# A change to a kernel

A Trainium2 kernel in raw Bass. Each change is traced through the code before it is run; then its result is given, and at the end why.

## The inputs

From the reference program:

~~~python
D_MODEL = 1024
BATCH = 1
SEQ = 2048
DEPTH = 1
DEC_BATCH = 1
DEC_SEQ = 32
PAST_LEN = 2048
CHUNK = 64
LEFT_CHUNKS = 8
BAND = (LEFT_CHUNKS + 1) * CHUNK
ATTN_WIDTH = D_MODEL // 2
N_HEADS = 8
HEAD_DIM = ATTN_WIDTH // N_HEADS
CONV_WIDTH = D_MODEL - ATTN_WIDTH
CONV_KERNEL = 31
REL_CLIP = 128
N_REL = 2 * REL_CLIP + 1
D_FF = -(-8 * D_MODEL // (3 * 256)) * 256
D_IN = 3 * ATTN_WIDTH + 2 * CONV_WIDTH
RMS_EPS = 1e-6
LN_EPS = 1e-5
NEG_INF = -1e30
kernel_name = "hymba_style_streaming_conformer_step"
_drawn_inputs = setup_inputs
def setup_inputs(seed: int = 0) -> dict:
    key = jax.random.key(seed)
    ks = jax.random.split(key, 20)
    f32 = jnp.float32
    nrm = lambda k, shape, scale: jax.random.normal(k, shape, f32) * scale
    w_past = min(LEFT_CHUNKS * CHUNK, PAST_LEN)
    return {
        "x_prompt": nrm(ks[0], (BATCH, SEQ, D_MODEL), 1.0),
        "x_sample": nrm(ks[1], (DEC_BATCH, DEC_SEQ, D_MODEL), 1.0),
        "cache_k": nrm(ks[2], (DEPTH, DEC_BATCH, w_past, N_HEADS, HEAD_DIM), 1.0),
        "cache_v": nrm(ks[3], (DEPTH, DEC_BATCH, w_past, N_HEADS, HEAD_DIM), 1.0),
        "state_conv": nrm(ks[4], (DEPTH, DEC_BATCH, CONV_KERNEL - 1, CONV_WIDTH), 1.0),
        "g_mix": 1.0 + nrm(ks[5], (DEPTH, D_MODEL), 0.02),
        "w_in": nrm(ks[6], (DEPTH, D_MODEL, D_IN), D_MODEL ** -0.5),
        "rel_table": nrm(ks[7], (DEPTH, N_HEADS, N_REL), 0.1),
        "w_dw": nrm(ks[8], (DEPTH, CONV_KERNEL, CONV_WIDTH), CONV_KERNEL ** -0.5),
        "b_dw": nrm(ks[9], (DEPTH, CONV_WIDTH), 0.02),
        "ln_g": 1.0 + nrm(ks[10], (DEPTH, CONV_WIDTH), 0.02),
        "ln_b": nrm(ks[11], (DEPTH, CONV_WIDTH), 0.02),
        "w_out": nrm(ks[12], (DEPTH, D_MODEL, D_MODEL), D_MODEL ** -0.5),
        "g_ffn": 1.0 + nrm(ks[13], (DEPTH, D_MODEL), 0.02),
        "w_gate": nrm(ks[14], (DEPTH, D_MODEL, D_FF), D_MODEL ** -0.5),
        "w_up": nrm(ks[15], (DEPTH, D_MODEL, D_FF), D_MODEL ** -0.5),
        "w_down": nrm(ks[16], (DEPTH, D_FF, D_MODEL), D_FF ** -0.5),
        "g_final": 1.0 + nrm(ks[17], (D_MODEL,), 0.02),
    }
def setup_inputs(seed=0):
    import zlib
    import numpy as np
    out = dict(_drawn_inputs(seed))
    spreads = {}
    factors = {'rel_table': 8.0,
     'b_dw': 3.404,
     'ln_g': 5.073,
     'ln_b': 6.289,
     'g_ffn': 3.922,
     'g_final': 2.865}
    for name, (base, spread) in spreads.items():
        noise = np.random.default_rng([zlib.crc32(name.encode()), seed]).standard_normal(out[name].shape)
        drawn = base * np.exp(spread * noise) if base else spread * noise
        out[name] = __import__('jax').numpy.asarray(drawn.astype(out[name].dtype))
    for name, factor in factors.items():
        out[name] = (out[name] * factor).astype(out[name].dtype)
    return out
~~~

## The kernel

This version passes the check below. Parts that the changes do not touch are left out, as marked.

~~~python
from contextlib import ExitStack
import concourse.bass as bass
from concourse import mybir
F32 = mybir.dt.float32
F32R = mybir.dt.float32r
ALU = mybir.AluOpType
ACT = mybir.ActivationFunctionType
AX_X = mybir.AxisListType.X
P = 128
D = 1024
KD = D // P
SEQ = 2048
TB = 512
NB = SEQ // TB
DEC = 32
W0 = TB + DEC
H = 8
HD = 64
AW = H * HD
FT = AW // P
CHUNK = 64
NPAIR = TB // P
BANDW = 640
FAR = 384
NEAR = BANDW - FAR
# ... lines 26 to 29 left out
F_CHUNKS = [8, 8, 6]
RMS_EPS = 1e-6
LN_EPS = 1e-5
NEG = -1e30
Q_SCALE = HD ** -0.5
U_IN, U_OUT = 20, 8
UNITS = U_IN + U_OUT + sum(2 * c + KD for c in F_CHUNKS)
C_GMIX, C_GFFN, C_GFIN = 0, 8, 16
C_BDW, C_LNG, C_LNB = 24, 28, 32
# ... lines 39 to 41 left out
C_ALL = C_PAST + FT * PAST
def unit_base(b, stage):
    u = UNITS * b
    if stage == "w_in":
        return u
    if stage == "w_out":
        return u + U_IN
    u += U_IN + U_OUT
    c = int(stage[-1])
    u += sum(2 * f + KD for f in F_CHUNKS[:c])
    return u if stage.startswith("gate_up") else u + 2 * F_CHUNKS[c]
def dve_evac_base(b, stage):
    return unit_base(b, stage) - (U_IN - 8) * (b + (stage != "w_in"))
def band_tiles(b, p):
    return [j for j in range(5) if b > 0 or p + j >= NPAIR]
def n_pairs(b):
    return NPAIR + (b == 0)
def build(nc, w_units, x_prompt, x_sample, cache_k, cache_v, consts, rel_near,
          y_prompt, y_sample, nk_prompt, nv_prompt, nc_prompt, nk_sample, nv_sample, nc_sample):
    ctx = ExitStack()
    with ctx:
        def sb(name, shape, dt=F32):
            return ctx.enter_context(nc.sbuf_tensor(name, shape, dt))
        def sem(name):
            return ctx.enter_context(nc.semaphore(name))
        x = sb("x", [P, KD, W0])
        kT = sb("kT", [P, FT, 2 * TB + DEC])
# ... lines 69 to 72 left out
        bias = sb("bias", [P, H, NEAR])
        cst = sb("cst", [P, C_ALL])
        rstd = sb("rstd", [P, W0])
        tmp = sb("tmp", [P, 2, W0])
        x_in = sb("x_in", [P, 2, D])
        ident = sb("ident", [P, P])
        ones_d = sb("ones_d", [P, P])
        ones_c = sb("ones_c", [P, P])
        mask_q = sb("mask_q", [P, P], F32R)
        mask_k = sb("mask_k", [P, CHUNK], F32R)
# ... lines 83 to 88 stand in the diff
        at = [0]
        def reserve(name, n_bytes):
            at[0] = -(-nc.sbuf_base // 32) * 32
            sb(name, [P, n_bytes // 4 + 16])
# ... lines 93 to 103 left out
        a_hi = place("a_hi", [P, KD, W0], F32R)
        a_lo = place("a_lo", [P, KD, W0], F32R)
        pT = place("pT", [P, 2, BANDW], start=base)
        k_st1 = place("k_st1", [P, 2 * TB + DEC], F32R)
        q_hi1 = place("q_hi1", [P, 640], F32R)
        q_lo1 = place("q_lo1", [P, 640], F32R)
# ... lines 110 to 115 left out
        q_hi = place("q_hi", [P, 640], F32R)
        q_lo = place("q_lo", [P, 640], F32R)
        k_st = place("k_st", [P, 2 * TB + DEC], F32R)
        k_of, q_hi_of, q_lo_of = [k_st, k_st1], [q_hi, q_hi1], [q_lo, q_lo1]
# ... lines 120 to 128 left out
        bank = [ctx.enter_context(nc.psum_tensor(f"bank{i}", [P, 512], F32)) for i in range(8)]
        t_bank = [bank[4], bank[5]]
        far_bank, near_bank = bank[4], bank[5]
        o_bank = [bank[6], bank[7]]
        io_bank = [[bank[4], bank[5]], [bank[6], bank[7]]]
        w_landed = [sem(f"w_landed{i}") for i in range(4)]
        w_high = sem("w_high")
        w_split = sem("w_split")
        unit_done = sem("unit_done")
        dve_freed = sem("dve_freed")
        act_freed = sem("act_freed")
        st_pe, st_act, st_dve = sem("st_pe"), sem("st_act"), sem("st_dve")
        setup_pool, setup_dve = sem("setup_pool"), sem("setup_dve")
        small_in, cache_in = sem("small_in"), sem("cache_in")
        x_landed = [sem(f"x_landed{i}") for i in range(NPAIR + 1)]
        io_turned, io_act, io_dve = sem("io_turned"), sem("io_act"), sem("io_dve")
# ... lines 145 to 157 stand in the diff
        out_landed = [sem(f"out_landed{i}") for i in range(NPAIR + 1)]
        cache_out = sem("cache_out")
        cache_turned_pe, cache_turned = sem("cache_turned_pe"), sem("cache_turned")
        block = ctx.enter_context(nc.Block())
        def parts(b):
            return [(0, TB, False)] + ([(TB, W0, True)] if b == 0 else [])
# ... lines 164 to 170 left out
        def width(b):
            return W0 if b == 0 else TB
# ... lines 173 to 175 left out
        def pairs_before(b):
            return H * sum(n_pairs(i) for i in range(b))
        def far_pairs(b):
            return [p for p in range(n_pairs(b)) if p == NPAIR or band_tiles(b, p)[0] < 3]
        def fars_before(b, h, p):
            return (H * sum(len(far_pairs(i)) for i in range(b)) + h * len(far_pairs(b))
                    + sum(f < p for f in far_pairs(b)))
# ... lines 183 to 186 left out
        def squares_base(b, part):
            return 20 * b + {"conv": 0, "w_out": FT, "down": FT + KD}[part]
        def low_base(b, part):
            return 3 * KD * b + {"w_in": 0, "w_out": KD, "gate_up": 2 * KD}[part]
# ... lines 191 to 203 left out
        def pair_slot(b, h, p):
            return (h * n_pairs(b) + p) % 2
        def head_tile(i, h):
            return slice(i + h // 2, i + h // 2 + 1) if isinstance(i, int) else bass.ds(i + h // 2, 1)
# ... lines 208 to 231 left out
        def _(pool):
# ... lines 233 to 247 left out
            def split(i, js=range(4), first=False):
                for j in js:
# ... lines 250 to 253 left out
                    pool.tensor_scalar(w_hi[:, j % 2, :], w_raw[:, j, :], 1.0, 1.0,
                                       ALU.mult, ALU.mult).then_inc(w_high, 1)
                    pool.wait_ge(w_high, i * 4 + (j + 1))
                    pool.tensor_tensor(w_lo[:, j % 2, :], w_raw[:, j, :], w_hi[:, j % 2, :].bitcast(F32),
                                       ALU.subtract).then_inc(w_split, 1)
            def low_operands(b, i, h):
                r0, r1, par = HD * (h % 2), HD * (1 - h % 2), h % 2
                w, k1 = (W0, 2 * TB + DEC) if b == 0 else (TB, 2 * TB)
                hp = head_tile(i, h)
                qh = q[r0:r0 + HD, hp, 0:w].rearrange("p a n -> p (a n)")
                high = q_hi_of[par][r0:r0 + HD, 0:w].bitcast(F32)
                pool.wait_ge(qk_high, i * 2 + (H * b + h + 1))
                pool.tensor_tensor(tick[r0:r0 + 32, 1:2], tick[r0:r0 + 32, 0:1], tick[r0:r0 + 32, 0:1], ALU.add)
                for o in (0, HD):
                    pool.tensor_tensor(q_lo_of[par][o:o + HD, 0:w], qh, high, ALU.subtract)
                pool.tensor_tensor(k_of[par][r1:r1 + HD, 0:k1],
                                   kT[r0:r0 + HD, hp, 0:k1].rearrange("p a n -> p (a n)"),
                                   k_of[par][r0:r0 + HD, 0:k1].bitcast(F32), ALU.subtract).then_inc(qk_low, 1)
            QUADS, IN_QUADS = UNITS // 4, U_IN // 4
            for b in range(NB):
                if b == 0:
# ... lines 275 to 283 stand in the diff
                    low_operands(b, i, 3)
                pool.wait_ge(qk_low, H * (b + 1))
# ... lines 286 to 289 left out
        def _(pe):
            pe.wait_ge(setup_pool, 1)
            stage_no = [0]
            def enter():
                if stage_no[0]:
                    pe.wait_ge(st_act, stage_no[0])
                    pe.wait_ge(st_dve, stage_no[0])
# ... lines 297 to 307 stand in the diff
                                wh = w_hi[:, j % 2, k * P:(k + 1) * P]
                                wl = w_lo[:, j % 2, k * P:(k + 1) * P]
                                if j == 0 and c0 == 0:
                                    pe.wait_ge(ready, ready_base + k + 1)
                                pe.matmul(out, wh, hi[:, k, c0:c1], start=(k == 0), stop=False)
                                pe.matmul(out, wh, lo[:, k, c0:c1], start=False, stop=False)
# ... lines 314 to 320 stand in the diff
                    last = pe.matmul((sample if s else main)[:, 0:c1 - c0], ones[:, :], rstd[:, c0:c1],
                                     start=True, stop=True)
                return last
# ... lines 324 to 333 left out
            for b in range(NB):
# ... lines 335 to 343 left out
                for t in range(n_pairs(b)):
                    n_tok = tokens(t)
                    pe.wait_ge(x_landed[t], 16 * (b + 1) if t < NPAIR else 16)
                    for half in range(2):
# ... lines 348 to 352 left out
                                                input_tile(t)[0:n_tok, k * P:(k + 1) * P],
                                                ident[0:n_tok, 0:n_tok])
# ... lines 355 to 363 stand in the diff
                        pe.wait_ge(v_turned, FT * b + t - 1)
                    for n in range(NPAIR):
                        last = pe.transpose(t_bank[t % 2][:, n * P:(n + 1) * P], probs[:, t, n * P:(n + 1) * P],
                                            ident[:, :])
# ... lines 368 to 386 stand in the diff
                        c0 = TB
                    else:
                        c0 = p * P
                        runs = []
                        for j in band_tiles(b, p):
# ... lines 392 to 397 left out
                    for bk, o0, o1, key in runs:
# ... lines 399 to 401 left out
                        last = pe.matmul(bank[bk][:, o0:o1], q_lo_of[par][:, c0:c0 + P], kk, start=False,
                                         stop=not masked)
                        if masked:
                            last = pe.matmul(bank[bk][:, 0:CHUNK], mask_q[:, :], mask_k[:, :],
                                             start=False, stop=True)
                    last.then_inc(scores, 1)
# ... lines 408 to 414 stand in the diff
                        if tiles:
                            pe.wait_ge(copied, n + 1)
                            for j, keys in tiles:
# ... lines 418 to 426 stand in the diff
                        pe.wait_ge(far_copied, i * (2 * len(far_pairs(b))) + (fars_before(b, h, p) + 2))
                    pe.wait_ge(near_copied, pair + 2)
                    for j, keys in far + near:
                        tile = phys(b, p + j) if p < NPAIR else NPAIR + j
                        last = pe.matmul(o_bank[h % 2][:, p * HD:(p + 1) * HD],
                                         pT[0:keys, pair_slot(b, h, p), j * P:(j + 1) * P],
                                         v[0:keys, tile, bass.ds(i * P + h * HD, HD)],
                                         start=(j, keys) == (far + near)[0], stop=(j, keys) == near[-1])
                    if p == npair - 1:
                        last.then_inc(pv_done, 1)
                def step(i, h, first=False, ending=False, last=False):
                    for p in range(npair):
                        if p + 2 < npair:
                            score(i, h, p + 2)
                        elif not last:
# ... lines 442 to 452 stand in the diff
                if b in CUT:
                    enter()
                    first, n_tok, n_t = (2 * TB, DEC, 1) if b == 0 else ((b % 2) * TB, P, NPAIR)
# ... lines 456 to 478 left out
                pe.wait_ge(sq_used, 2 + squares_base(b, "w_out") + KD)
                column_sum(b, ones_d, bank[6], bank[7]).then_inc(summed, 1)
# ... lines 481 to 483 left out
                pe.wait_ge(sq_used, 2 + squares_base(b, "down") + KD)
# ... lines 485 to 489 left out
                for t in range(n_pairs(b)):
                    n_tok = tokens(t)
                    for half in range(2):
                        pe.wait_ge(x_gained, KD * b + 4 * half + 4)
# ... lines 494 to 501 left out
        def _(act):
            stage_no = [0]
# ... lines 504 to 511 stand in the diff
                    act.wait_ge(st_dve, stage_no[0])
            def leave():
                act.drain().then_inc(st_act, 1)
                stage_no[0] += 1
# ... lines 516 to 519 left out
            def input_norms(b):
                junk = tmp[:, :, :].rearrange("p a n -> p (a n)")[:, 0:D]
                done = sum(n_pairs(i) for i in range(b))
                for t in range(n_pairs(b)):
                    n = tokens(t)
                    act.wait_ge(x_landed[t], 16 * (b + 1) if t < NPAIR else 16)
                    act.activation(junk[0:n, :], input_tile(t)[0:n, :], ACT.Square,
                                   accum_out=small[0:n, 24 + t:25 + t]).then_inc(act_chain, 1)
# ... lines 528 to 530 left out
                act.activation(small[:, 24:28], small[:, 24:28], ACT.Sqrt, bias=RMS_EPS,
                               scale=1.0 / D).then_inc(col_root, 1)
            fetch(0)
            for t in range(FT):
                act.wait_ge(cache_turned_pe, t + 1)
                act.activation(kT[:, t, TB:2 * TB], t_bank[t % 2][:, :], ACT.Copy).then_inc(cache_turned, 1)
# ... lines 537 to 542 left out
            for b in range(NB):
                for t in range(n_pairs(b)):
                    n_tok = tokens(t)
                    act.wait_ge(io_turned, 2 * n_io + 1)
                    act.activation(x[:, 0:4, t * P:t * P + n_tok],
                                   io_bank[n_io % 2][0][:, :].rearrange("p (k n) -> p k n", k=4)[:, :, 0:n_tok],
                                   ACT.Copy).then_inc(io_act, 1)
                    n_io += 1
                def split_high(part):
                    for k in range(KD):
                        act.wait_ge(scaled, (2 * b + (part == "gate_up")) * KD + k + 1)
                        act.activation(a_hi[:, k, 0:width(b)], tmp[:, k % 2, 0:width(b)],
                                       ACT.Copy).then_inc(high_ready, 1)
                def root(main, sample, eps):
                    for c0, c1, s in parts(b):
                        last = act.activation(rstd[:, c0:c1], (sample if s else main)[:, 0:c1 - c0], ACT.Sqrt,
                                              bias=eps)
                    last.then_inc(root_ready, 1)
                split_high("w_in")
                u0 = unit_base(b, "w_in")
                for c in range(FT):
                    act.wait_ge(unit_done, u0 + 2 * c + 2)
                    if c >= 2:
                        act.wait_ge(dve_freed, 4 + dve_evac_base(b, "w_in") + 2 * (c - 1))
                    for c0, c1, group in halves_of(b):
# ... lines 568 to 574 stand in the diff
                            src = bank[group + t][:, off:off + c1 - c0]
                            if n == 0:
                                last = act.activation(q[:, t, c0:c1], src, ACT.Copy, scale=Q_SCALE)
# ... lines 578 to 582 left out
                        last.then_inc(act_freed, 1)
                for t in range(FT):
                    act.wait_ge(v_turned_pe, FT * b + t + 1)
                    if b == 0:
                        act.activation(v[0:DEC, 2 * NPAIR, t * P:(t + 1) * P],
                                       bank[6 + t % 2][0:DEC, 0:P], ACT.Copy)
                    c = (b % 2) * NPAIR
# ... lines 590 to 595 stand in the diff
                    act.wait_ge(centred, FT * b + k + 1)
                    act.wait_ge(sq_used, squares_base(b, "conv") + k + 1)
                    for c0, c1, s in parts(b):
# ... lines 599 to 626 stand in the diff
                    else:
# ... lines 628 to 636 stand in the diff
                        act.wait_ge(far_turned, i * (2 * len(far_pairs(b))) + (fars_before(b, h, p) + 1))
# ... lines 638 to 643 stand in the diff
                        if p:
                            copy_far(i, h, p - 1)
                        elif not first:
# ... lines 647 to 654 stand in the diff
                if b in CUT:
                    enter()
                    n_tok, n_t = (DEC, 1) if b == 0 else (P, NPAIR)
                    nk, nv, ncv = (nk_sample, nv_sample, nc_sample) if b == 0 else (nk_prompt, nv_prompt, nc_prompt)
                    r0 = TB - DEC if b == 0 else 0
                    for t in range(n_t):
                        act.wait_ge(cache_turned_pe, cached + 1)
                        dst = rows[0:n_tok, t // 2, (t % 2) * AW:(t % 2 + 1) * AW]
                        act.activation(dst, t_bank[0][0:n_tok, :], ACT.Copy).then_inc(cache_turned, 1)
                        cached += 1
                        act.wait_ge(cache_turned, cached)
                        act.dma_start(nk[r0 + t * P:r0 + t * P + n_tok, :], dst).then_inc(cache_out, 16)
                    act.wait_ge(cache_turned_pe, cached + 1)
                    act.activation(rstd[0:PAST, 0:AW], t_bank[1][0:PAST, :], ACT.Copy).then_inc(cache_turned, 1)
                    cached += 1
                    act.wait_ge(cache_turned, cached)
                    act.dma_start(ncv, rstd[0:PAST, 0:AW]).then_inc(cache_out, 16)
                    if b == 0:
                        act.dma_start(nv[r0:r0 + DEC, :], v[0:DEC, 2 * NPAIR, :]).then_inc(cache_out, 16)
# ... lines 674 to 706 left out
                for c, nf in enumerate(F_CHUNKS):
                    u0 = unit_base(b, f"gate_up{c}")
# ... lines 709 to 733 left out
                for t in range(n_pairs(b)):
# ... lines 735 to 739 left out
                    act.activation(rows[0:n_tok, t % NPAIR, 0:512], io_bank[n_io % 2][0][0:n_tok, :], ACT.Copy,
                                   scale=small[0:n_tok, 32 + 2 * t:33 + 2 * t]).then_inc(io_act, 1)
# ... lines 742 to 749 left out
        def _(dve):
            stage_no = [0]
            made = [0]
            def link(ins, at=None, lag=0):
                ins.then_inc(chain, 1)
                made[0] += 1
                dve.wait_ge(chain, made[0] - lag if at is None else at + (made[0] - lag))
            def enter():
                if stage_no[0]:
                    dve.wait_ge(st_pe, stage_no[0])
                    dve.wait_ge(st_act, stage_no[0])
            def leave():
                dve.drain().then_inc(st_dve, 1)
                stage_no[0] += 1
# ... lines 764 to 769 stand in the diff
            dve.memset(small[:, 57:58], 0.0).then_inc(prod_low, 2)
            leave()
# ... lines 772 to 785 left out
            for b in range(NB):
# ... lines 787 to 829 left out
                def gate(c):
# ... lines 831 to 836 left out
                    last.then_inc(dve_freed, 2)
                def first_tap(c):
                    dve.tensor_scalar(y[:, c, 0:YWb], u[:, c, 0:YWb],
                                      cst[:, C_WDW + c * TAPS:C_WDW + c * TAPS + 1],
                                      cst[:, C_BDW + c:C_BDW + c + 1], ALU.mult, ALU.add).then_inc(chain, 1)
                    made[0] += 1
                def taps(c0, turn0, turn1):
                    n0 = made[0]
                    with dve.Fori(turn0, turn1) as i:
                        for s in range(6):
                            for c in range(2):
                                dve.wait_ge(chain, i * 12 + (n0 - 12 * turn0 + s * 2 + c - 1))
                                dve.scalar_tensor_tensor(
                                    out=y[:, c0 + c, 0:YWb], in0=u[:, c0 + c, bass.ds(i * 6 + (s + 1), YWb)],
                                    scalar=cst[:, bass.ds(i * 6 + (C_WDW + (c0 + c) * TAPS + s + 1), 1)],
                                    in1=y[:, c0 + c, 0:YWb], op0=ALU.mult, op1=ALU.add).then_inc(chain, 1)
                    made[0] += 12 * (turn1 - turn0)
                gate(0)
                gate(1)
# ... lines 856 to 863 stand in the diff
                dve.tensor_copy(tail[:, :, :], u[:, :, TB:TB + PAST])
                if b == 0:
# ... lines 866 to 870 left out
                def y_part(k, c0, c1, s):
                    return y[:, k, TB + PAST:TB + PAST + DEC] if s else y[:, k, c0:c1]
                for k in range(1, FT):
                    for c0, c1, s in parts(b):
                        last = dve.tensor_tensor(rstd[:, c0:c1], y_part(0, c0, c1, s) if k == 1 else rstd[:, c0:c1],
                                                 y_part(k, c0, c1, s), ALU.add)
                    if k < FT - 1:
# ... lines 878 to 887 stand in the diff
                    n1 = squares_base(b, part) + n
                    dve.wait_ge(sq_ready, at + (n1 + 1))
                    dve.wait_ge(sq_used, at + (n1 + 2))
# ... lines 891 to 934 stand in the diff
                    for j0, j1, keys in ([(3, 4, P), (4, 5, DEC)] if p == NPAIR else
                                         [(tile_parts(b, p)[1][0][0], 5, P)]):
                        last = dve.tensor_copy(pT[0:keys, slot, j0 * P:j1 * P],
                                               near_bank[0:keys, (j0 - 3) * P:(j1 - 3) * P])
                    last.then_inc(near_copied, 1)
                def take_output(i, h):
                    head, par = i * 2 + (H * b + h), h % 2
# ... lines 942 to 946 left out
                    dve.tensor_tensor(inverse[:, 0:NPAIR], sums[:, par, 0, 0:NPAIR], sums[:, par, 1, 0:NPAIR],
                                      ALU.add).then_inc(totals, 1)
                    dve.wait_ge(totals, i * 4 + (2 * (H * b + h) + 1))
                    if b == 0:
                        dve.reciprocal(inverse[0:DEC, NPAIR:], inverse[0:DEC, NPAIR:])
                    dve.reciprocal(inverse[:, 0:NPAIR], inverse[:, 0:NPAIR]).then_inc(totals, 1)
                    dve.wait_ge(totals, i * 4 + (2 * (H * b + h) + 2))
# ... lines 954 to 958 left out
                def step(i, h, first=False, ending=False, last=False):
                    made[0] = n0 + h * per_head
                    for p in range(npair):
# ... lines 962 to 964 left out
                        elif not first:
                            copy_near(i, h - 1, npair - 2 + p)
# ... lines 967 to 972 stand in the diff
                take_output(H // 2 - 2, 3)
                made[0] = n0 + H * per_head
                leave()
                if b in CUT:
                    enter()
# ... lines 978 to 983 left out
                def add_residual(stage, part=None):
                    u0 = unit_base(b, stage)
                    if part:
                        link(dve.memset(rstd[:, 0:w], 0.0))
                    with dve.Fori(0, 2) as i:
                        for j in range(4):
                            dve.wait_ge(unit_done, i * 4 + (u0 + j + 1))
# ... lines 991 to 993 left out
                            last.then_inc(dve_freed, 1)
# ... lines 995 to 1000 left out
                for c, nf in enumerate(F_CHUNKS):
                    u0 = unit_base(b, f"gate_up{c}")
                    with dve.Fori(0, nf // 2) as i:
                        for j in range(2):
                            dve.wait_ge(gate_ready, i * 2 + (gate_base(b, c) + j + 1))
                            dve.wait_ge(unit_done, i * 4 + (u0 + 2 * j + 2))
# ... lines 1007 to 1009 left out
                            last.then_inc(dve_freed, 2)
                            dve.wait_ge(prod_high, i * 2 + (prod_base(b, c) + j + 1))
                            f = bass.ds(i * 2 + j, 1)
                            dve.tensor_tensor(act_lo[:, f, 0:w].rearrange("p a n -> p (a n)"), tmp[:, j, 0:w],
                                              act_hi[:, f, 0:w].rearrange("p a n -> p (a n)").bitcast(F32),
                                              ALU.subtract).then_inc(prod_low, 1)
# ... lines 1016 to 1019 left out
                dve.reciprocal(small[:, 32:40], small[:, 32:40]).then_inc(out_rstd, 1)
# ... lines 1021 to 1023 left out
                for t in range(n_pairs(b)):
                    n_tok = tokens(t)
                    if t == NPAIR:
                        dve.wait_ge(out_landed[0], 16 * (b + 1))
                    dve.wait_ge(io_turned, 2 * n_io + 2)
                    dve.tensor_scalar(rows[0:n_tok, t % NPAIR, 512:D], io_bank[n_io % 2][1][0:n_tok, :],
# ... lines 1030 to 1036 stand in the diff
    from concourse.bass_utils import run_bass_kernel_spmd
    nc = bacc.Bacc("TRN2", target_bir_lowering=False, num_devices=1)
    a = {k: np.asarray(v_) for k, v_ in inputs.items()}
    def unit(w, n, k0=0, kt=KD):
        t = w[k0 * P:(k0 + kt) * P, n * P:(n + 1) * P].reshape(kt, P, P).transpose(1, 0, 2).reshape(P, kt * P)
# ... lines 1042 to 1044 left out
    w_in, w_out, w_g, w_u, w_d = (a[n][0] for n in ("w_in", "w_out", "w_gate", "w_up", "w_down"))
# ... lines 1046 to 1086 left out
~~~

## The check

Each version is built for the chip and then run in the instruction-level simulator with its race detector on. The run must end, and the outputs must be finite and agree with the reference within bounds. A version can fail by a data race, a semaphore race, a deadlock, NaN or inf, wrong values, a read of memory that it has not written, or a refusal by the build. The simulator fills memory that was never written with NaN and refuses most reads of bytes that still belong to an earlier tile. The race detector takes semaphore waits and drains, with what follows from them, as order. Queue order serves between TensorE's matmuls and transposes, except in the row-tile case below; on another engine it does not order a compute instruction's write after an earlier compute instruction's read, whatever the distance. It also counts as data races, when nothing orders them, two engines on one PSUM bank and 32-partition quadrant, reads included; two matmuls from different row tiles of one tiling mode into one bank and quadrant; and two Pool instructions in which different Q7 cores both read or both write the same 16 partitions, the cores being counted from each operand's start partition. A wait on an engine's compute instruction covers its earlier compute instructions. Most reads of SBUF or PSUM bytes last written under another tensor's name are refused, padding included.

## Change 1, to the kernel above

~~~diff
--- before.py
+++ after.py
@@ -83,6 +83,7 @@
         tail = sb("tail", [P, FT, PAST])
         tail_s = sb("tail_s", [P, FT, PAST])
         small = sb("small", [P, 64])
+        shift = sb("shift", [P, NPAIR + 1, 4])
         sums = sb("sums", [P, 2, 2, NPAIR + 1])
         inverse = sb("inverse", [P, NPAIR + 1])
         tick = sb("tick", [P, 2])
@@ -145,13 +146,15 @@
         col_root, diag_ready, rstd_spread = sem("col_root"), sem("diag_ready"), sem("rstd_spread")
         sq_ready, sq_used, summed, root_ready = sem("sq_ready"), sem("sq_used"), sem("summed"), sem("root_ready")
         scaled, high_ready, a_low = sem("scaled"), sem("high_ready"), sem("a_low")
-        y_sum, mean_ready, centred, y_scaled = sem("y_sum"), sem("mean_ready"), sem("centred"), sem("y_scaled")
+        y_sum, mean_ready, centred = sem("y_sum"), sem("mean_ready"), sem("centred")
+        conv_rstd, y_scaled = sem("conv_rstd"), sem("y_scaled")
         gate_ready, prod_high, prod_low = sem("gate_ready"), sem("prod_high"), sem("prod_low")
         v_turned_pe, v_turned = sem("v_turned_pe"), sem("v_turned")
         x_gained, out_summed, out_root, out_rstd = sem("x_gained"), sem("out_summed"), sem("out_root"), sem("out_rstd")
         chain, act_chain, pool_chain = sem("chain"), sem("act_chain"), sem("pool_chain")
         qk_high, qk_low = sem("qk_high"), sem("qk_low")
-        scores, shift_ready, exp_done = sem("scores"), sem("shift_ready"), sem("exp_done")
+        scores, shift_ready = sem("scores"), sem("shift_ready")
+        far_exp, exp_done = sem("far_exp"), sem("exp_done")
         far_turned, near_turned = sem("far_turned"), sem("near_turned")
         far_copied, near_copied = sem("far_copied"), sem("near_copied")
         pv_done, totals, o_done, o_turned = sem("pv_done"), sem("totals"), sem("o_done"), sem("o_turned")
@@ -275,9 +278,11 @@
                     split(0, first=True)
                 with pool.Fori(QUADS * b + (b == 0), QUADS * b + IN_QUADS) as i:
                     split(i)
+                pool.wait_ge(w_split, UNITS * b + U_IN)
+                low_operands(b, 0, 0)
+                pool.wait_ge(qk_low, H * b + 1)
                 split(QUADS * b + IN_QUADS, js=(0, 1))
                 pool.wait_ge(w_split, UNITS * b + U_IN + 2)
-                low_operands(b, 0, 0)
                 low_operands(b, 0, 1)
                 with pool.Fori(0, H // 2 - 1) as i:
                     low_operands(b, i, 2)
@@ -297,11 +302,13 @@
             def leave():
                 pe.drain().then_inc(st_pe, 1)
                 stage_no[0] += 1
-            def linear(b, stage, u0, quads, hi, lo, kt, freed, freed_base, ready, ready_base):
+            def linear(b, u0, quads, hi, lo, kt, freed, freed_base, ready, ready_base, gates=None):
                 with pe.Fori(0, quads) as i:
                     for j in range(4):
                         pe.wait_ge(w_split, i * 4 + (u0 + j + 1))
                         pe.wait_ge(freed, i * 4 + (freed_base + j + 1))
+                        if gates is not None and j % 2 == 0:
+                            pe.wait_ge(dve_freed, gates + j + 2)
                         for c0, c1, group in halves_of(b):
                             out = bank[group + j][:, 0:c1 - c0]
                             for k in range(kt):
@@ -314,7 +321,7 @@
                                 last = pe.matmul(out, wl, hi[:, k, c0:c1], start=False, stop=(k == kt - 1))
                         last.then_inc(unit_done, 1)
             def project(b, stage, hi, lo, kt, quads, ready, ready_base):
-                linear(b, stage, unit_base(b, stage), quads, hi, lo, kt, dve_freed, dve_evac_base(b, stage),
+                linear(b, unit_base(b, stage), quads, hi, lo, kt, dve_freed, dve_evac_base(b, stage),
                        ready, ready_base)
             def column_sum(b, ones, main, sample):
                 for c0, c1, s in parts(b):
@@ -355,9 +362,8 @@
                         last.then_inc(io_turned, 1)
                     n_io += 1
                 project(b, "w_in", a_hi, a_lo, KD, 2, a_low, low_base(b, "w_in"))
-                pe.wait_ge(dve_freed, 4 + dve_evac_base(b, "w_in") + 8)
-                linear(b, "w_in", unit_base(b, "w_in") + 8, 3, a_hi, a_lo, KD, act_freed, 12 * b,
-                       a_low, low_base(b, "w_in"))
+                linear(b, unit_base(b, "w_in") + 8, 3, a_hi, a_lo, KD, act_freed, 12 * b,
+                       a_low, low_base(b, "w_in"), gates=4 + dve_evac_base(b, "w_in") + 4)
                 pe.wait_ge(act_freed, 4 + 12 * (b + 1))
                 for t in range(FT):
                     if t >= 2:
@@ -368,19 +374,16 @@
                     if b == 0:
                         last = pe.transpose(bank[6 + t % 2][0:DEC, 0:P], probs[:, t, TB:W0], ident[:, :])
                     last.then_inc(v_turned_pe, 1)
-                pe.wait_ge(y_sum, b + 1)
-                column_sum(b, ones_c, bank[0], bank[1]).then_inc(mean_ready, 1)
-                pe.wait_ge(sq_used, 2 + squares_base(b, "conv") + FT)
-                column_sum(b, ones_c, bank[2], bank[3]).then_inc(summed, 1)
-                leave()
-                enter()
                 npair = n_pairs(b)
                 def score(i, h, p):
                     pair = i * (2 * npair) + (pairs_before(b) + h * npair + p)
                     par = h % 2
                     if p == 0:
                         pe.wait_ge(qk_low, i * 2 + (H * b + h + 1))
-                    pe.wait_ge(exp_done, pair + 1)
+                    pe.wait_ge(shift_ready, pair + 1)
+                    h2, p2 = (h, p - 2) if p >= 2 else (h - 1, p - 2 + npair)
+                    if p2 in far_pairs(b) and (p >= 2 or h or not isinstance(i, int)):
+                        pe.wait_ge(far_exp, i * (2 * len(far_pairs(b))) + (fars_before(b, h2, p2) + 1))
                     s = 2 * pair_slot(b, h, p)
                     if p == NPAIR:
                         runs = [(s, 0, FAR, TB), (s + 1, 0, P + DEC, TB + FAR)]
@@ -408,7 +411,7 @@
                 def turn(i, h, p):
                     pair = i * (2 * npair) + (pairs_before(b) + h * npair + p)
                     far = i * (2 * len(far_pairs(b))) + fars_before(b, h, p)
-                    pe.wait_ge(exp_done, pair + 3)
+                    pe.wait_ge(exp_done, pair + 1)
                     for tiles, tb, copied, n, turned in ((tile_parts(b, p)[0], far_bank, far_copied, far, far_turned),
                                                          (tile_parts(b, p)[1], near_bank, near_copied, pair,
                                                           near_turned)):
@@ -418,9 +421,11 @@
                                 last = pe.transpose(tb[0:keys, (j % 3) * P:(j % 3 + 1) * P],
                                                     probs[:, p, j * P:j * P + keys], ident[:, :])
                             last.then_inc(turned, 1)
-                def weigh(i, h, p):
+                def weigh(i, h, p, first=False):
                     pair = i * (2 * npair) + (pairs_before(b) + h * npair + p)
                     far, near = tile_parts(b, p)
+                    if p == 0 and first:
+                        pe.wait_ge(root_ready, 2 * b + 1)
                     if p == 0:
                         pe.wait_ge(o_done, i * 2 + (H * b + h + 1))
                     if far:
@@ -442,11 +447,16 @@
                             score(i, h + 1, p + 2 - npair)
                         turn(i, h, p)
                         if p:
-                            weigh(i, h, p - 1)
+                            weigh(i, h, p - 1, first)
                         elif not first:
                             weigh(i, h - 1, npair - 1)
+                pe.wait_ge(v_turned, FT * (b + 1))
+                pe.wait_ge(y_sum, b + 1)
+                column_sum(b, ones_c, o_bank[0], o_bank[1]).then_inc(mean_ready, 1)
                 score(0, 0, 0)
                 score(0, 0, 1)
+                pe.wait_ge(sq_used, 2 + squares_base(b, "conv") + FT)
+                column_sum(b, ones_c, o_bank[0], o_bank[1]).then_inc(summed, 1)
                 attend(pe, step)
                 weigh(H // 2 - 2, 3, npair - 1)
                 leave()
@@ -504,8 +514,7 @@
             act.wait_ge(small_in, 32)
             act.wait_ge(setup_pool, 1)
             act.activation(small[:, 63:64], cst[:, 0:1], ACT.Copy).then_inc(act_freed, 4)
-            act.activation(small[:, 62:63], cst[:, 0:1], ACT.Copy).then_inc(exp_done, 2)
-            act.activation(small[:, 61:62], cst[:, 0:1], ACT.Copy).then_inc(far_copied, 1)
+            act.activation(small[:, 62:63], cst[:, 0:1], ACT.Copy).then_inc(far_copied, 1)
             def enter():
                 if stage_no[0]:
                     act.wait_ge(st_pe, stage_no[0])
@@ -568,7 +577,18 @@
                         last = act.activation(tmp[:, c % 2, c0:c1],
                                               bank[group + (2 * c + 1) % 4][:, 0:c1 - c0], ACT.Sigmoid)
                     last.then_inc(gate_ready, 1)
+                def qk_operands(i, h):
+                    r0, par, hp = HD * (h % 2), h % 2, head_tile(i, h)
+                    qh = q[r0:r0 + HD, hp, 0:width(b)].rearrange("p a n -> p (a n)")
+                    for o in (0, HD):
+                        act.activation(q_hi_of[par][o:o + HD, 0:width(b)], qh, ACT.Copy)
+                    act.activation(k_of[par][r0:r0 + HD, 0:k1], kT[r0:r0 + HD, hp, 0:k1].rearrange("p a n -> p (a n)"),
+                                   ACT.Copy).then_inc(qk_high, 1)
+                k1 = 2 * TB + DEC if b == 0 else 2 * TB
                 for n in range(3):
+                    if n == 2:
+                        act.wait_ge(act_freed, 4 + 12 * b + 8)
+                        qk_operands(0, 0)
                     for t in range(FT):
                         act.wait_ge(unit_done, u0 + 8 + 4 * n + t + 1)
                         for c0, c1, group, off, s in pieces_of(b):
@@ -590,6 +610,7 @@
                     act.activation(v[:, c:c + NPAIR, t * P:(t + 1) * P],
                                    t_bank[t % 2][:, :].rearrange("p (k n) -> p k n", k=4),
                                    ACT.Copy).then_inc(v_turned, 1)
+                qk_operands(0, 1)
                 def y_part(k, c0, c1, s):
                     return y[:, k, TB + PAST:TB + PAST + DEC] if s else y[:, k, c0:c1]
                 for k in range(FT):
@@ -599,28 +620,11 @@
                         last = act.activation(tmp[:, k % 2, c0:c1], y_part(k, c0, c1, s), ACT.Square)
                     last.then_inc(sq_ready, 1)
                 act.wait_ge(summed, 2 * b + 1)
-                root(bank[2], bank[3], LN_EPS)
-                for k in range(FT):
-                    act.wait_ge(y_scaled, FT * b + k + 1)
-                    for c0, c1, s in parts(b):
-                        yp = y_part(k, c0, c1, s)
-                        act.activation(yp, yp, ACT.Silu, bias=cst[:, C_LNB + k:C_LNB + k + 1],
-                                       scale=cst[:, C_LNG + k:C_LNG + k + 1])
-                leave()
-                enter()
+                root(o_bank[0], o_bank[1], LN_EPS)
                 npair = n_pairs(b)
-                k1 = 2 * TB + DEC if b == 0 else 2 * TB
-                def qk_operands(i, h):
-                    r0, par, hp = HD * (h % 2), h % 2, head_tile(i, h)
-                    qh = q[r0:r0 + HD, hp, 0:width(b)].rearrange("p a n -> p (a n)")
-                    for o in (0, HD):
-                        act.activation(q_hi_of[par][o:o + HD, 0:width(b)], qh, ACT.Copy)
-                    act.activation(k_of[par][r0:r0 + HD, 0:k1], kT[r0:r0 + HD, hp, 0:k1].rearrange("p a n -> p (a n)"),
-                                   ACT.Copy).then_inc(qk_high, 1)
                 def exponentials(i, h, p):
-                    act.wait_ge(shift_ready, i * (2 * npair) + (pairs_before(b) + h * npair + p + 1))
-                    slot, par = pair_slot(b, h, p), h % 2
-                    s, m = 2 * slot, 8 * slot
+                    act.wait_ge(shift_ready, i * (2 * npair) + (pairs_before(b) + h * npair + p + 3))
+                    s, par = 2 * pair_slot(b, h, p), h % 2
                     r, far0, near0, near1 = P, 0, 0, BANDW
                     if p == NPAIR:
                         r, near1 = DEC, TB + DEC
@@ -628,9 +632,10 @@
                         far0, near0 = band_tiles(b, p)[0] * P, max(band_tiles(b, p)[0] - 3, 0) * P
                     if p in far_pairs(b):
                         act.activation(probs[0:r, p, far0:FAR], bank[s][0:r, far0:FAR], ACT.Exp,
-                                       bias=small[0:r, m + 2:m + 3], accum_out=sums[0:r, par, 0, p:p + 1])
+                                       bias=shift[0:r, p, 2:3],
+                                       accum_out=sums[0:r, par, 0, p:p + 1]).then_inc(far_exp, 1)
                     near = probs[0:r, p, FAR + near0:near1]
-                    act.activation(near, near, ACT.Exp, bias=small[0:r, m + 3:m + 4],
+                    act.activation(near, near, ACT.Exp, bias=shift[0:r, p, 3:4],
                                    accum_out=sums[0:r, par, 1, p:p + 1]).then_inc(exp_done, 1)
                 def copy_far(i, h, p):
                     if p in far_pairs(b):
@@ -638,6 +643,13 @@
                         c0 = tile_parts(b, p)[0][0][0] * P
                         act.activation(pT[:, pair_slot(b, h, p), c0:FAR], far_bank[:, c0:FAR],
                                        ACT.Copy).then_inc(far_copied, 1)
+                def normed_swish():
+                    for k in range(FT):
+                        act.wait_ge(y_scaled, FT * b + k + 1)
+                        for c0, c1, s in parts(b):
+                            yp = y_part(k, c0, c1, s)
+                            act.activation(yp, yp, ACT.Silu, bias=cst[:, C_LNB + k:C_LNB + k + 1],
+                                           scale=cst[:, C_LNG + k:C_LNG + k + 1])
                 def step(i, h, first=False, ending=False, last=False):
                     for p in range(npair):
                         exponentials(i, h, p)
@@ -647,8 +659,8 @@
                             copy_far(i, h - 1, npair - 1)
                     if not ending:
                         qk_operands(i, h + 2)
-                qk_operands(0, 0)
-                qk_operands(0, 1)
+                    if first:
+                        normed_swish()
                 attend(act, step)
                 copy_far(H // 2 - 2, 3, npair - 1)
                 leave()
@@ -764,6 +776,7 @@
             dve.memset(sums[:, :, :, :], 0.0)
             dve.memset(tail[:, :, :], 0.0).then_inc(dve_freed, 4)
             dve.memset(small[:, 60:61], 0.0).then_inc(near_copied, 1)
+            dve.memset(small[:, 61:62], 0.0).then_inc(shift_ready, 2)
             dve.memset(small[:, 59:60], 0.0).then_inc(o_done, 2)
             dve.wait_ge(small_in, 32)
             dve.memset(small[:, 58:59], 0.0).then_inc(sq_used, 2)
@@ -856,8 +869,9 @@
                 dve.wait_ge(dve_freed, 4 + dve_evac_base(b, "w_in") + 4)
                 first_tap(0)
                 first_tap(1)
-                taps(0, 0, 3)
+                taps(0, 0, 2)
                 gate(2)
+                taps(0, 2, 3)
                 gate(3)
                 taps(0, 3, 5)
                 dve.wait_ge(dve_freed, 4 + dve_evac_base(b, "w_in") + 8)
@@ -878,10 +892,13 @@
                         link(last)
                 last.then_inc(y_sum, 1)
                 dve.wait_ge(mean_ready, b + 1)
+                if b == 0:
+                    for t in (q_hi, q_lo, q_hi1, q_lo1):
+                        dve.memset(t[:, W0:640].bitcast(F32), 0.0)
                 for k in range(FT):
                     for c0, c1, s in parts(b):
                         yp = y_part(k, c0, c1, s)
-                        last = dve.tensor_tensor(yp, yp, bank[1 if s else 0][:, 0:c1 - c0], ALU.subtract)
+                        last = dve.tensor_tensor(yp, yp, o_bank[int(s)][:, 0:c1 - c0], ALU.subtract)
                     last.then_inc(centred, 1)
                 link(dve.memset(rstd[:, 0:w], 0.0))
                 def add_square(n, slot, part, at=0):
@@ -891,44 +908,31 @@
                     dve.tensor_tensor(rstd[:, 0:w], rstd[:, 0:w], tmp[:, slot, 0:w], ALU.add).then_inc(sq_used, 1)
                 for k in range(FT):
                     add_square(k, k % 2, "conv")
-                dve.wait_ge(root_ready, 2 * b + 1)
-                link(dve.reciprocal(rstd[:, 0:w], rstd[:, 0:w]))
-                for k in range(FT):
-                    for c0, c1, s in parts(b):
-                        yp = y_part(k, c0, c1, s)
-                        last = dve.tensor_tensor(yp, yp, rstd[:, c0:c1], ALU.mult)
-                    last.then_inc(y_scaled, 1)
-                leave()
-                enter()
                 npair = n_pairs(b)
                 per_head = shift_links(b)
-                if b == 0:
-                    for t in (q_hi, q_lo, q_hi1, q_lo1):
-                        last = dve.memset(t[:, W0:640].bitcast(F32), 0.0)
-                    link(last)
                 n0 = made[0]
                 def shifts(i, h, p):
                     here = i * (2 * per_head)
                     dve.wait_ge(scores, i * (2 * npair) + (pairs_before(b) + h * npair + p + 1))
-                    s, m = 2 * pair_slot(b, h, p), 8 * pair_slot(b, h, p)
+                    s = 2 * pair_slot(b, h, p)
                     if p == NPAIR:
                         r, far0, near0, near1 = DEC, 0, 0, P + DEC
                     else:
                         r, far0, near0, near1 = P, band_tiles(b, p)[0] * P, max(band_tiles(b, p)[0] - 3, 0) * P, NEAR
                     out = probs[0:r, p, FAR + near0:FAR + near1]
-                    far_max, top = small[0:r, m:m + 1], small[0:r, m + 1:m + 2]
+                    far_max, near_max = shift[0:r, p, 0:1], shift[0:r, p, 1:2]
+                    far_shift, near_shift = shift[0:r, p, 2:3], shift[0:r, p, 3:4]
                     farb = cst[0:r, bass.ds(i * 2 + (C_FARB + h), 1)]
                     hb = bias[0:r, bass.ds(i * 2 + h, 1), near0:near1].rearrange("p a n -> p (a n)")
                     if p in far_pairs(b):
                         link(dve.tensor_tensor(out, bank[s + 1][0:r, near0:near1], hb, ALU.add), here, 1)
-                        link(dve.reduce_max(far_max, bank[s][0:r, far0:FAR], AX_X), here, 1)
-                        link(dve.reduce_max(top, out, AX_X), here)
-                        link(dve.tensor_scalar(top, far_max, farb, top, ALU.add, ALU.max), here)
-                        dve.tensor_scalar(small[0:r, m + 2:m + 3], top, -1.0, farb, ALU.mult, ALU.add)
+                        link(dve.tensor_reduce(far_max, bank[s][0:r, far0:FAR], AX_X, ALU.max, negate=True), here, 1)
+                        link(dve.tensor_reduce(near_max, out, AX_X, ALU.max, negate=True), here)
+                        link(dve.tensor_scalar(near_shift, far_max, farb, near_max, ALU.subtract, ALU.min), here)
+                        dve.tensor_scalar(far_shift, near_shift, farb, None, ALU.add).then_inc(shift_ready, 1)
                     else:
                         link(dve.tensor_tensor(out, bank[s + 1][0:r, near0:near1], hb, ALU.add), here)
-                        link(dve.reduce_max(top, out, AX_X), here)
-                    dve.tensor_scalar(small[0:r, m + 3:m + 4], top, -1.0, None, ALU.mult).then_inc(shift_ready, 1)
+                        dve.tensor_reduce(near_shift, out, AX_X, ALU.max, negate=True).then_inc(shift_ready, 1)
                 def copy_near(i, h, p):
                     dve.wait_ge(near_turned, i * (2 * npair) + (pairs_before(b) + h * npair + p + 1))
                     slot = pair_slot(b, h, p)
@@ -967,6 +971,17 @@
                         if p == 3 and not first:
                             take_output(i, h - 1)
                     assert made[0] == n0 + (h + 1) * per_head
+                    if first:
+                        normalize_conv()
+                def normalize_conv():
+                    dve.wait_ge(root_ready, 2 * b + 1)
+                    dve.reciprocal(rstd[:, 0:w], rstd[:, 0:w]).then_inc(conv_rstd, 1)
+                    dve.wait_ge(conv_rstd, b + 1)
+                    for k in range(FT):
+                        for c0, c1, s in parts(b):
+                            yp = y_part(k, c0, c1, s)
+                            last = dve.tensor_tensor(yp, yp, rstd[:, c0:c1], ALU.mult)
+                        last.then_inc(y_scaled, 1)
                 attend(dve, step)
                 for p in (npair - 2, npair - 1):
                     copy_near(H // 2 - 2, 3, p)
@@ -1030,7 +1045,7 @@
                                       small[0:n_tok, 32 + 2 * t:33 + 2 * t], None, ALU.mult).then_inc(io_dve, 1)
                     n_io += 1
 def shift_links(b):
-    return sum(4 if p == NPAIR or band_tiles(b, p)[0] < 3 else 2 for p in range(n_pairs(b)))
+    return sum(4 if p == NPAIR or band_tiles(b, p)[0] < 3 else 1 for p in range(n_pairs(b)))
 def kernel(**inputs):
     import numpy as np
     import concourse.bacc as bacc
~~~

### Trace

1. Hunks in order.
- `shift` [P,5,4] F32 is new; the semaphores `conv_rstd` and `far_exp` are new.
- Pool: `low_operands(b, 0, 0)` moves before the two w_out splits, between waits on `w_split` and `qk_low`.
- PE: `linear` loses `stage` and gains `gates`; one wait becomes waits on j=0 and j=2. One leave/enter goes. Mean and square sums move to banks 6 and 7. `score` waits on `shift_ready` and `far_exp`. `turn` waits `pair + 1`. `weigh` waits `root_ready`.
- ACT: the `exp_done` seed goes, `qk_operands(0,0)` moves to n==2 and `(0,1)` to after the v copies; biases come from `shift`; the Silu follows head 0; one leave/enter goes.
- DVE: `shift_ready` is seeded with 2, `gate(2)` comes one turn earlier, the q padding memset moves, the shift maths uses negated maxima, normalisation follows head 0, one leave/enter goes. `shift_links` gives 4 or 1.

2. Stage counts. PE, ACT and DVE each lose exactly one `leave()`/`enter()` pair per block, at the same place. The numbers in `st_pe`, `st_act`, `st_dve` stay matched.

3. `gates`. Do the k, q, v units overwrite gate banks too early? Units 4 and 5 sit in bank index 0 and 1 and belong to `gate(2)`; units 6 and 7 belong to `gate(3)`. `gates = 4 + base + 4`. At j=0 the wait is 4+base+6, which is three gates at 2 each; at j=2 it is 4+base+8, four gates. In later trips both are already met. ACT's sigmoid read precedes each gate through `gate_ready`. `gate(2)` itself needs sigmoid 2, which needs only gate 0 freed, so no cycle appears.

4. Taps. `taps(0, 2, 3)` takes n0 after 24 links; at i=2 the wait is n0 + 2s + c - 1, the same spacing as the unsplit loop. `gate(2)` feeds u tile 2, which this loop does not read.

5. Early operands. At n==2 ACT waits `act_freed` 4+12b+8, so q (n=0) and kT (n=1) are complete. Pool needs all 20 splits first; split 19 needs PE near unit 17, which needs `act_freed` 12b+10, six real evacuations at most. Those come before the n==2 copies, so Pool and ACT do not wait on each other. The Pool waits on either side of `low_operands(b, 0, 0)` separate its cores from those of the neighbouring splits.

6. Memory under those operands. `q_hi1`, `q_lo1`, `k_st1` are laid out after `pT` at `base`, with `a_hi` and `a_lo`. ACT writes `q_hi1` and its half of `k_st1` after the v copies, by which time every w_in unit has been waited on, so the a_hi reads are over. `q_hi`, `q_lo`, `k_st` lie after lines 110 to 115, which are left out; whether they lie over something live during w_in, such as u, cannot be seen. This remains unknown and gives no finding.

7. Padding memset at b=0, columns 544 to 639. It runs after `mean_ready`, hence after PE's w_in reads. The first score that reads these columns is p=4, c0=512. That score waits `shift_ready` 5, meaning three shifts, which DVE issues after the memsets; a wait on an engine's compute instruction covers its earlier compute instructions. Scores 0 and 1 read columns 0 to 255 only.

8. Sums in banks 6 and 7. Before the mean, PE waits `v_turned` FT*(b+1), which covers ACT's reads of banks 4 to 7. The square sum overwrites the mean after `sq_used`, which DVE increments after its subtractions from `o_bank`. ACT's root reads these banks and `weigh(0,0,0)` waits `root_ready` 2b+1. That flag arrives, since step p=1 passes `first` and calls `weigh(i, h, 0, first)`. The PSUM page counts any two engines in one bank and quadrant as a collision; every pair here has a semaphore between it.

9. Score banks. Pair n reuses the banks of pair n-2. `shift_ready` is seeded 2, so `pair + 1` means shift n-2 is done: bank s+1 and DVE's far maximum are finished. ACT's far exponential reads bank s, released by `far_exp`. At b=0 far pairs are 2, 3, 4. For head h, p=2: p2=0 is not far, so no wait; the last reader of that bank s is pair n-4, (h-1,3), for which `score(h,0)` already waited. For p=3 it is (h-1,4), waited on by `score(h,1)`. In the Fori, h=3 at p=0 gives h2=2 and p2=npair-2 with the stride 2*len, so counts are right. At (0,0) with p<2 the wait is skipped; the previous block's stages have closed.

10. ACT side. `exponentials` waits pair+3, i.e. its own shift done. `exp_done` has no seed and `turn` waits `pair + 1`. Is any other printed line still counting the old seed? None is printed; the start of `take_output` (lines 942 to 946) is left out.

11. `shift` reuse. DVE writes `shift[p]` for head h after `scores` of (h,p). PE issues that score after `turn(h-1,p)`: with npair=4, `score(h,0)` is issued at p=2, after turns 0 and 1. That turn waited `exp_done` of (h-1,p), so ACT's bias reads are over. The same path protects `probs[p]`. Column 2 is read only in far pairs, where it is written; rows read are 0:r, as written.

12. Shift maths. far_max = -max(far), near_max = -max(near). (far_max - farb) min near_max = -max(max far + farb, max near). far_shift adds farb. The signs are correct. Links: far has 4, near 1, agreeing with `shift_links`. The lag-0 link before the reduce makes `out` visible; the VectorE page warns that same-engine read-after-write needs such a wait, and the chain gives it. Each DVE instruction has at most one PSUM tensor.

13. Deadlock of the first head. PE: mean, score 0, score 1, square sum, then step. DVE: squares, shifts 0 and 1, shifts 2, copy_near 0. PE step 0: score 2 (needs shift 0), turn 0 (needs exp 0, after root). Step 1: score 3, turn 1 needs copy_near 0, which DVE does after shifts 2, already fed. Last: turn npair-1 needs a copy_near DVE does in head 1 after `normalize_conv`, which needs only `root_ready`. ACT finishes exponentials and `qk_operands(0,2)`, then Silu waits `y_scaled`, from that same `normalize_conv`. `score(1,0)` needs Pool's head 1, whose splits need only w_in units done. No cycle.

14. `normalize_conv`. The centred y is ordered through `sq_used`, `summed`, `root_ready`. The reciprocal is followed by `conv_rstd` b+1 before use, and keeps `chain` counts untouched. rstd has no other printed user during attention.

15. Weighing. Nothing printed fails. The riskiest access is ACT's early write of `q_hi`, `k_st` over an unseen layout; its operands are closed by `act.wait_ge(act_freed, 4 + 12 * b + 8)`. In PSUM the riskiest is `weigh` into bank 6, closed by `pe.wait_ge(root_ready, 2 * b + 1)`. If a fault exists, a data race or a wrong-name read there would come first; the forecast is a pass.

Verdict before the run: it passes the check (chance of passing: 76 in 100).

### Result

The version passed the check.

## Why change 1 passed

A near version failed with a data race:

~~~text
PsumBankConflict: PSUM bank conflict (core 0): DVE READ(bank1) and the earlier PE WRITE(bank1) both use PSUM bank 1, partitions 0-31, and nothing orders them: the earlier instruction is PE instruction #1045 and engine DVE is only synchronized with PE instructions through #1043.
Prior Instruction I-1603 :  PE Matmult out=[dt.float32@bank1_set+128:[[512, 128], [1, 128]]] in=[dt.float32r@k_st_60_set:[[1056, 128], [1, 128]], dt.float32r@q_lo_59_set:[[640, 128], [1, 128]]] start_tensor_calc=False stop_tensor_calc=True tile_size=(128, 128) tile_position=(0, 0)  update:S[scores]++1
[cut]
~~~

From that version to this one (the hunks that bear on the fault; 4 others are left out):

~~~diff
--- before.py
+++ after.py
@@ -620,10 +621,9 @@
                     last.then_inc(sq_ready, 1)
                 act.wait_ge(summed, 2 * b + 1)
-                root(bank[2], bank[3], LN_EPS)
+                root(o_bank[0], o_bank[1], LN_EPS)
                 npair = n_pairs(b)
                 def exponentials(i, h, p):
                     act.wait_ge(shift_ready, i * (2 * npair) + (pairs_before(b) + h * npair + p + 3))
-                    slot, par = pair_slot(b, h, p), h % 2
-                    s, m = 2 * slot, 8 * slot
+                    s, par = 2 * pair_slot(b, h, p), h % 2
                     r, far0, near0, near1 = P, 0, 0, BANDW
                     if p == NPAIR:
@@ -899,5 +899,5 @@
                     for c0, c1, s in parts(b):
                         yp = y_part(k, c0, c1, s)
-                        last = dve.tensor_tensor(yp, yp, bank[1 if s else 0][:, 0:c1 - c0], ALU.subtract)
+                        last = dve.tensor_tensor(yp, yp, o_bank[int(s)][:, 0:c1 - c0], ALU.subtract)
                     last.then_inc(centred, 1)
                 link(dve.memset(rstd[:, 0:w], 0.0))
~~~

PE now issues `score(0, 0, 0)` and `score(0, 0, 1)` straight after the mean's `column_sum`, with no stage exit between. For pairs 0 and 1, `s = 2 * pair_slot(b, h, p)` gives banks 0 to 3. Any reader of a conv sum still in those banks would meet a score write.

The mean's reader is kept clear by `last = dve.tensor_tensor(yp, yp, o_bank[int(s)][:, 0:c1 - c0], ALU.subtract)`, which reads bank 6 or 7. PE next writes those banks in the square sum, behind `pe.wait_ge(sq_used, 2 + squares_base(b, "conv") + FT)`.

The near version had `bank[1 if s else 0]` there. At b=0 the sample part reads bank 1. The message names that DVE read and a PE matmul on `q_lo` and `k_st` at bank 1 + 128, which fits pair 0 with its one band tile, j=4. DVE had waited only for `mean_ready`, likely PE #1043; the score's #1045 is later.

The rule is in the check and the message: two engines on one bank and quadrant need an order. The PSUM page gives it as a real collision on trn2.

`root(o_bank[0], o_bank[1], LN_EPS)` is the companion edit: the old `bank[2]`, `bank[3]` no longer hold the square sum; ACT would have taken roots of scores of pair 1, except in bank 2 at b=0, which pair 1 does not write because it is not a far pair there (not run).

The trace in hindsight. Step 12 slips on one point: only in the near branch does a lag-0 link stand before the reduce of `out`; in the far branch that wait comes from the lag-1 link on the `far_max` reduce, and it still covers the add. No other false step was found. Step 8 decided it: the sums sit in banks 6 and 7, DVE subtracts from `o_bank`, and `sq_used` and `root_ready` order the later writes. Step 9 counts the readers of the score banks correctly, but neither step says outright that a mean left in banks 0 and 1 would meet the first score, and step 15 ranks `weigh` into bank 6 as the riskiest PSUM access instead.

Steps 6 and 10 left open the layout of `q_hi`, `q_lo`, `k_st` and the start of `take_output`; the pass settles both for the simulator only. Step 13's DVE order inside `step` rested partly on left-out lines.

To carry over. When a stage barrier is removed and a PSUM result moves to other banks, check that every reader on every engine names the new banks, and that nothing issued after the producer writes the bank a reader still uses.
